# A change to a kernel

A Trainium2 kernel in Tile. Each change is traced through the code before it is run; then its result is given, and at the end why.

## The inputs

From the reference program:

~~~python
D_MODEL = 1024
BATCH = 1
SEQ = 1024
DEPTH = 1
N_META = 16
D_MIX = D_MODEL
D_SC = D_MIX // 2
D_CF = D_MIX - D_SC
N_GROUPS_SC = 8
N_GROUPS_CF = 8
SC_WIDTH = 3
CF_WIDTH = 31
D_IN = 3 * D_SC + 2 * D_CF
PEER_HEADS = 8
PEER_N_KEYS = 128
PEER_N_EXPERTS = PEER_N_KEYS * PEER_N_KEYS
PEER_D_KEY = 256
PEER_D_HALF = PEER_D_KEY // 2
PEER_TOPK = 16
PEER_CHUNK = 256
EPS = 1e-6
kernel_name = "hymba_conv_peer_block"
_drawn_inputs = setup_inputs
def setup_inputs(seed: int = 0) -> dict:
    key = jax.random.key(seed)
    ks = jax.random.split(key, 20)
    f32 = jnp.float32
    nrm = lambda k, shape, s: (jax.random.normal(k, shape, f32) * s)
    gain = lambda k, shape: 1.0 + 0.02 * jax.random.normal(k, shape, f32)
    return {
        "x": nrm(ks[0], (BATCH, SEQ, D_MODEL), 1.0),
        "meta_tokens": nrm(ks[1], (N_META, D_MODEL), 1.0),
        "norm_mix_g": gain(ks[2], (DEPTH, D_MODEL)),
        "w_in": nrm(ks[3], (DEPTH, D_MODEL, D_IN), D_MODEL ** -0.5),
        "sc_conv_w": nrm(ks[4], (DEPTH, SC_WIDTH, D_SC), SC_WIDTH ** -0.5),
        "cf_conv_w": nrm(ks[5], (DEPTH, CF_WIDTH, D_CF), CF_WIDTH ** -0.5),
        "cf_conv_b": nrm(ks[6], (DEPTH, D_CF), 0.02),
        "cf_ln_g": gain(ks[7], (DEPTH, D_CF)),
        "cf_ln_b": nrm(ks[8], (DEPTH, D_CF), 0.02),
        "out_norm_g_sc": gain(ks[9], (DEPTH, D_SC)),
        "out_norm_g_cf": gain(ks[10], (DEPTH, D_CF)),
        "w_out": nrm(ks[11], (DEPTH, D_MIX, D_MODEL), D_MIX ** -0.5),
        "norm_ffn_g": gain(ks[12], (DEPTH, D_MODEL)),
        "peer_w_q": nrm(ks[13], (DEPTH, D_MODEL, PEER_HEADS * PEER_D_KEY), D_MODEL ** -0.5),
        "peer_sub_keys": nrm(ks[14], (DEPTH, PEER_HEADS, 2, PEER_N_KEYS, PEER_D_HALF), PEER_D_HALF ** -0.5),
        "peer_u": nrm(ks[15], (DEPTH, PEER_N_EXPERTS, D_MODEL), D_MODEL ** -0.5),
        "peer_v": nrm(ks[16], (DEPTH, PEER_N_EXPERTS, D_MODEL), PEER_HEADS ** -0.5),
        "final_norm_g": gain(ks[17], (D_MODEL,)),
    }
def setup_inputs(seed=0):
    import zlib
    import numpy as np
    out = dict(_drawn_inputs(seed))
    spreads = {}
    factors = {'cf_ln_g': 8.695,
     'cf_ln_b': 9.595,
     'out_norm_g_sc': 10.845,
     'out_norm_g_cf': 9.925,
     'norm_ffn_g': 10.172,
     'final_norm_g': 8.335}
    for name, (base, spread) in spreads.items():
        noise = np.random.default_rng([zlib.crc32(name.encode()), seed]).standard_normal(out[name].shape)
        drawn = base * np.exp(spread * noise) if base else spread * noise
        out[name] = __import__('jax').numpy.asarray(drawn.astype(out[name].dtype))
    for name, factor in factors.items():
        out[name] = (out[name] * factor).astype(out[name].dtype)
    return out
~~~

## The kernel

This version passes the check below.

~~~python
import numpy as np
from contextlib import ExitStack
import concourse.bacc as bacc
import concourse.bass as bass
import concourse.tile as tile
from concourse import mybir
from concourse.bass_utils import run_bass_kernel_spmd
from concourse.masks import make_identity
F32 = mybir.dt.float32
F32R = mybir.dt.float32r
BF16 = mybir.dt.bfloat16
I32 = mybir.dt.int32
U16 = mybir.dt.uint16
AF = mybir.ActivationFunctionType
OP = mybir.AluOpType
AX = mybir.AxisListType
PSUM = bass.MemoryType.PSUM
DRAM = bass.MemoryType.DRAM
P = 128
D = 1024
KD = D // P
SEQ = 1024
META = 16
C = 512
SCW = 3
CFW = 31
HALO = CFW - 1
HEADS = 8
NK = 128
TOPK = 16
HK = HEADS * TOPK
EPS = 1e-6
NEG = -3.0e38
SLOTS = 64
ND = 5
NG = SEQ // P - ND
NT = ND + NG
GRP = 4
GB_T = 64
GB, LAG = 7, 5
AHEAD = range(1, NK, 8)
RATE = 0.7
BATCH = {7: 0, 11: 4, 13: 6, 15: 7}
STEP = 6
LEAD = 4
def segments(n):
    m = -(-n // 512)
    step = -(-n // m)
    step += step % 2
    return [slice(i, min(i + step, n)) for i in range(0, n, step)]
class Block:
    def __init__(self, ctx, tc, t):
        self.ctx, self.tc, self.nc, self.t = ctx, tc, tc.nc, t
        self.n = 0
        self.last = {}
        self.const = ctx.enter_context(self.pool("const", 1))
        self.small = ctx.enter_context(self.pool("small", 2))
        self.keep = ctx.enter_context(self.pool("keep", 1))
        self.ptr = ctx.enter_context(self.pool("ptr", 2, space=PSUM))
        self.pmm = ctx.enter_context(self.pool("pmm", 2, space=PSUM))
        self.pms = ctx.enter_context(self.pool("pms", 4, space=PSUM))
        self.dram = ctx.enter_context(self.pool("dram", 1, space=DRAM))
    def pool(self, name, bufs, right=False, **kw):
        self.n += 1
        if "space" not in kw:
            kw["reuse_waits"] = "tile"
        if right:
            kw["side"] = "right"
        return self.tc.tile_pool(name=f"{name}{self.n}", bufs=bufs, **kw)
    def name(self, s):
        self.n += 1
        return f"{s}_{self.n}"
    def tile(self, pool, shape, dt, tag, bufs=None):
        kw = {} if bufs is None else {"bufs": bufs}
        return pool.tile(shape, dt, tag=tag, name=self.name(tag), **kw)
    def constants(self):
        nc, t, const = self.nc, self.t, self.const
        self.ident = self.tile(const, [P, P], F32, "ident")
        make_identity(nc, self.ident)
        self.identb = self.tile(const, [P, P], BF16, "identb")
        nc.scalar.copy(self.identb, self.ident)
        self.ones = self.tile(const, [P, P], F32, "ones")
        nc.vector.memset(self.ones, 1.0 / C)
        nrow = SCW + CFW + 5
        with self.pool("vec", 1) as vec:
            rows = self.tile(vec, [P, C], F32, "rows")
            nc.scalar.dma_start(rows[0:SCW], t["sc_conv_w"][0])
            nc.scalar.dma_start(rows[SCW:SCW + CFW], t["cf_conv_w"][0])
            for i, k in enumerate(("cf_conv_b", "cf_ln_g", "cf_ln_b", "out_norm_g_sc", "out_norm_g_cf")):
                r = SCW + CFW + i
                nc.scalar.dma_start(rows[r:r + 1], t[k][0:1])
            self.cols = self.tile(const, [P, 4, nrow], F32, "cols")
            ps = self.tile(self.ptr, [P, 4, P], F32, "tr")
            for c in range(4):
                nc.tensor.transpose(ps[:, c, :nrow], rows[:nrow, c * P:(c + 1) * P], self.ident[:nrow, :nrow])
            nc.vector.tensor_copy(self.cols, ps[:, :, :nrow])
        self.h_d = self.tile(self.dram, [SEQ, D], F32, "hd")
        self.x_d = self.tile(self.dram, [NG * P, D], F32, "xd")
        self.p_d = self.tile(self.dram, [len(AHEAD), P, ND * P], F32, "pd")
        self.g_d = self.tile(self.dram, [NK // 2, NK, ND * P // GB_T, 2, GB_T], F32, "gd")
    def gain(self, pool, ap):
        g = self.tile(pool, [P, D], F32, "gain")
        self.nc.scalar.dma_start(g, ap.broadcast_to([P, D]))
        return g
    def rsqrt(self, out, ms, scale, n, pool, tag):
        nc = self.nc
        p = out.shape[0]
        a = self.tile(pool, [P, n], F32, tag + "a")[:p]
        nc.vector.tensor_scalar(a, ms, scale, EPS, op0=OP.mult, op1=OP.add)
        s = self.tile(pool, [P, n], F32, tag + "s")[:p]
        nc.scalar.activation(s, a, AF.Sqrt)
        nc.vector.reciprocal(s, s)
        nc.vector.tensor_tensor(a, a, s, op=OP.mult)
        nc.vector.tensor_tensor(a, a, s, op=OP.mult)
        nc.vector.tensor_scalar(a, a, -0.5, 1.5, op0=OP.mult, op1=OP.add)
        nc.vector.tensor_tensor(out, s, a, op=OP.mult)
    def row_norms(self, rows, g):
        nc, n = self.nc, len(rows)
        ss, r = (self.tile(self.small, [P, NT], F32, tag)[:, :n] for tag in ("ss", "rs"))
        if any(p < P for _, _, p in rows):
            nc.vector.memset(ss, 1.0)
        for i, (dst, src, p) in enumerate(rows):
            nc.scalar.activation(dst, src, AF.Square, accum_out=ss[:p, i:i + 1])
        self.rsqrt(r, ss, 1.0 / D, n, self.small, "rq")
        for i, (dst, src, p) in enumerate(rows):
            nc.vector.scalar_tensor_tensor(dst, src, r[:p, i:i + 1], g[:p], op0=OP.mult, op1=OP.mult)
    def split(self, hi, lo, src, scale=None, eng=None):
        nc = self.nc
        eng = eng or nc.vector
        if scale is None:
            nc.scalar.copy(hi, src)
            self.mark(eng.tensor_tensor(lo, src, hi.bitcast(F32), op=OP.subtract))
        else:
            nc.scalar.activation(hi, src, AF.Copy, scale=scale)
            nc.vector.scalar_tensor_tensor(lo, src, scale, hi.bitcast(F32), op0=OP.mult, op1=OP.subtract)
    def rows_to_T(self, dst, src, col, p=P):
        nc = self.nc
        hi, lo = dst
        for q in range(2):
            ps = self.tile(self.ptr, [P, 4, P], F32, "tr")
            for k in range(4):
                nc.tensor.transpose(ps[:, k, :p], src[:, (4 * q + k) * P:(4 * q + k + 1) * P], self.ident[:p, :p])
            self.split(hi[:, 4 * q:4 * q + 4, col:col + p], lo[:, 4 * q:4 * q + 4, col:col + p], ps[:, :, :p])
    def weight(self, src, pool=None, eng=None):
        a = src.shape[1]
        raw, hi, lo = (self.tile(pl, [P, D], dt, tag, bufs=2).rearrange("p (a b) -> p a b", a=a)
                       for pl, dt, tag in ((self.wst, F32, "wraw"), (pool or self.wst, F32R, "whi"),
                                           (pool or self.wst, F32R, "wlo")))
        with self.tc.high_priority(offset=400):
            self.nc.sync.dma_start(raw, src)
            self.split(hi, lo, raw, eng=eng)
        return hi, lo
    def mm3(self, ps, lhs, rhs, ks, first=True, final=True):
        (lh, ll), (rh, rl) = lhs, rhs
        n = len(ks)
        for i, (a, b) in enumerate(ks):
            self.nc.tensor.matmul(ps, lh(a), rh(b), start=first and i == 0, stop=False)
            self.nc.tensor.matmul(ps, lh(a), rl(b), start=False, stop=False)
            last = self.nc.tensor.matmul(ps, ll(a), rh(b), start=False, stop=final and i == n - 1)
        self.mark(last)
    def pair(self, pool, n, tag):
        return [self.tile(pool, [P, KD, n], F32R, tag + s) for s in ("hi", "lo")]
    def front(self, route_ctx):
        nc, t, cw = self.nc, self.t, self.cols
        V = nc.vector
        hi_pri = lambda: self.tc.high_priority(offset=400)
        N = META + SEQ
        segs = segments(N)
        acts_ctx = self.pool("acts", 1)
        acts = acts_ctx.__enter__()
        xT = self.pair(acts, N, "a")
        with self.pool("rows", 4) as rows:
            gmix = self.tile(rows, [P, D], F32, "gmix", bufs=1)
            nc.scalar.dma_start(gmix, t["norm_mix_g"][0:1].broadcast_to([P, D]))
            todo = [(t["meta_tokens"], META, 0)]
            todo += [(t["x"][0, i * P:(i + 1) * P], P, META + i * P) for i in range(NT)]
            for a, b in ((0, 2), (2, 5), (5, NT + 1)):
                batch = []
                for src, p, col in todo[a:b]:
                    xt = self.tile(rows, [P, D], F32, "x", bufs=NT + 1)[:p]
                    nc.sync.dma_start(xt, src)
                    batch.append((self.tile(rows, [P, D], F32, "xn")[:p], xt, p))
                self.row_norms(batch, gmix)
                for (xn, _, p), (_, _, col) in zip(batch, todo[a:b]):
                    self.rows_to_T(xT, xn, col, p)
        w_in = t["w_in"][0].rearrange("(k p) n -> p k n", p=P)
        def proj(blk, use):
            wh, wl = self.weight(w_in[:, :, blk * P:(blk + 1) * P])
            for s in segs:
                ps = self.tile(self.pms, [P, 512], F32, "ms")[:, :s.stop - s.start]
                self.mm3(ps, (lambda a: wh[:, a, :], lambda a: wl[:, a, :]),
                         (lambda b: xT[0][:, b, s], lambda b: xT[1][:, b, s]), [(k, k) for k in range(KD)])
                with hi_pri():
                    use(s, ps)
        with self.pool("conv", 1) as conv:
            cf = self.tile(conv, [P, 4, SEQ], F32, "cf")
            early_ctx = self.pool("early", 1, right=True)
            early = early_ctx.__enter__()
            sc = self.tile(early, [P, 4, SEQ], F32, "sc")
            us = {}
            def cf_proj(b):
                sg = self.tile(conv, [P, N], F32, "sg", bufs=2)
                proj(16 + b, lambda s, ps: nc.scalar.activation(sg[:, s], ps, AF.Sigmoid))
                u = us[b] = self.tile(early, [P, HALO + N], F32, "uz", bufs=2)
                V.memset(u[:, :HALO], 0.0)
                proj(12 + b, lambda s, ps: V.tensor_tensor(
                    u[:, HALO + s.start:HALO + s.stop], ps, sg[:, s], op=OP.mult))
            def cf_conv(b):
                y = cf[:, b, :]
                for k in range(CFW):
                    src = us[b][:, META + k:META + k + SEQ]
                    w = cw[:, b, SCW + k:SCW + k + 1]
                    if k == 0:
                        V.tensor_scalar(y, src, w, cw[:, b, SCW + CFW:SCW + CFW + 1], op0=OP.mult, op1=OP.add)
                    else:
                        V.scalar_tensor_tensor(y, src, w, y, op0=OP.mult, op1=OP.add)
            def short_conv(b):
                cg = self.tile(conv, [P, N], F32, "sg", bufs=2)
                proj(8 + b, lambda s, ps: nc.scalar.copy(cg[:, s], ps))
                z = self.tile(early, [P, SCW - 1 + N], F32, "z")
                V.memset(z[:, :SCW - 1], 0.0)
                proj(b, lambda s, ps: V.tensor_tensor(
                    z[:, SCW - 1 + s.start:SCW - 1 + s.stop], ps, cg[:, s], op=OP.mult))
                y = sc[:, b, :]
                with hi_pri():
                    for k in range(SCW):
                        src = z[:, META + k:META + k + SEQ]
                        w = cw[:, b, k:k + 1]
                        if k == 0:
                            V.tensor_scalar(y, src, w, None, op0=OP.mult)
                        else:
                            V.scalar_tensor_tensor(y, src, w, y, op0=OP.mult, op1=OP.add)
                def gated(s, ps):
                    a = max(s.start, META)
                    yv = y[:, a - META:s.stop - META]
                    V.tensor_tensor(yv, yv, ps[:, a - s.start:], op=OP.mult)
                proj(4 + b, gated)
            cf_proj(0)
            for b in range(4):
                if b < 3:
                    cf_proj(b + 1)
                short_conv(b)
                cf_conv(b)
            ys = self.pair(acts, N, "a")
            pq = self.tile(self.pms, [P, 512], F32, "ms")
            iw = SCW + CFW
            rs = self.tile(self.keep, [P, 2, NT], F32, "rscf")
            def to_ys(half, src):
                for b in range(4):
                    for s in segments(SEQ):
                        sq = self.tile(conv, [P, N], F32, "sg", bufs=2)
                        nc.scalar.square(sq[:, s], src[:, b, s])
                        for i in range(s.start // P, s.stop // P):
                            o = half * 64 + b * 16 + i
                            nc.tensor.matmul(pq[:, o:o + 1], sq[:, i * P:(i + 1) * P], self.ones[:, 0:1],
                                             start=True, stop=True)
                        self.split(ys[0][:, half * 4 + b, s], ys[1][:, half * 4 + b, s], src[:, b, s],
                                   cw[:, b, iw + 3 + half:iw + 4 + half])
                sm = self.tile(self.small, [P, NT], F32, "smt")
                V.tensor_reduce(sm, pq[:, half * 64:half * 64 + 64].rearrange("p (b i) -> p i b", b=4)[:, :NT, :],
                                axis=AX.X, op=OP.add)
                self.rsqrt(rs[:, half, :], sm, 1.0, NT, self.small, "rw")
            to_ys(0, sc)
            early_ctx.__exit__(None, None, None)
            right = self.ctx.enter_context(ExitStack())
            hp = right.enter_context(self.pool("h", 1, right=True))
            w_out = t["w_out"][0].rearrange("(k p) n -> p k n", p=P)
            hs = []
            for i in range(NT):
                h = self.tile(hp, [P, D], F32, f"h{i}")
                nc.sync.dma_start(h, t["x"][0, i * P:(i + 1) * P])
                hs.append(h)
            W = 256
            def project(half, cb, i, w):
                ps = self.tile(self.pmm, [P, 512], F32, "mm")[:, :W]
                sl = slice(i * P, (i + 1) * P)
                self.mm3(ps, (lambda a: ys[0][:, a, sl], lambda a: ys[1][:, a, sl]),
                         (lambda b: w[0][:, b, :], lambda b: w[1][:, b, :]),
                         [(4 * half + k, k) for k in range(4)])
                hv = hs[i][:, cb * W:(cb + 1) * W]
                V.scalar_tensor_tensor(hv, ps, rs[:, half, i:i + 1], hv, op0=OP.mult, op1=OP.add)
            def first_half():
                for cb in range(D // W):
                    w = self.weight(w_out[:, 0:4, cb * W:(cb + 1) * W])
                    for i in range(NT):
                        project(0, cb, i, w)
                        yield
            first = first_half()
            def beside(n):
                for _ in range(n):
                    next(first, None)
            beside(STEP)
            for s in segments(SEQ):
                n = s.stop - s.start
                pm = self.tile(self.pms, [P, 512], F32, "ms")[:, :n]
                for b in range(4):
                    nc.tensor.matmul(pm, self.ones, cf[:, b, s], start=b == 0, stop=b == 3)
                beside(STEP)
                for b in range(4):
                    V.tensor_tensor(cf[:, b, s], cf[:, b, s], pm, op=OP.subtract)
                pv = self.tile(self.pms, [P, 512], F32, "ms")[:, :n]
                for b in range(4):
                    sq = self.tile(conv, [P, N], F32, "sg", bufs=2)[:, :n]
                    nc.scalar.square(sq, cf[:, b, s])
                    nc.tensor.matmul(pv, self.ones, sq, start=b == 0, stop=b == 3)
                beside(STEP)
                rstd = self.tile(conv, [P, n], F32, "rstd")
                self.rsqrt(rstd, pv, 1.0, n, conv, "ln")
                for b in range(4):
                    y = cf[:, b, s]
                    V.tensor_tensor(y, y, rstd, op=OP.mult)
                    nc.scalar.activation(y, y, AF.Silu, bias=cw[:, b, iw + 2:iw + 3], scale=cw[:, b, iw + 1:iw + 2])
            to_ys(1, cf)
            for _ in first:
                pass
        more = right.enter_context(self.pool("more", 1, right=True))
        rows = right.enter_context(self.pool("rows2", 2, right=True))
        gffn = self.tile(rows, [P, D], F32, "gffn", bufs=1)
        nc.scalar.dma_start(gffn, t["norm_ffn_g"][0:1].broadcast_to([P, D]))
        w = [self.weight(w_out[:, 4:8, cb * W:(cb + 1) * W], more if cb < 2 else None) for cb in range(D // W)]
        def norm(tiles, nT, base):
            batch = [(self.tile(rows, [P, D], F32, "xn"), hs[i], P) for i in tiles]
            self.row_norms(batch, gffn)
            for i, (xn, _, _) in zip(tiles, batch):
                nc.sync.dma_start(self.h_d[i * P:(i + 1) * P], hs[i])
                if base:
                    nc.sync.dma_start(self.x_d[(i - base) * P:(i - base + 1) * P], xn)
                self.rows_to_T(nT, xn, (i - base) * P)
        for i in range(NT):
            for cb in range(D // W):
                project(1, cb, i, w[cb])
            if 0 < i <= ND:
                norm([i - 1], self.nT, 0)
        acts_ctx.__exit__(None, None, None)
        self.route = route_ctx.__enter__()
        nT_ctx = self.pool("nTg", 1)
        nT = [self.nT, self.pair(nT_ctx.__enter__(), NG * P, "m")]
        for i in range(ND, NT):
            norm([i], nT[1], ND)
        right.close()
        w_q = t["peer_w_q"][0].rearrange("(k p) n -> p k n", p=P)
        route = self.route
        scan_ctx = self.pool("scan", 2)
        scan = self.scan = scan_ctx.__enter__()
        self.iota16 = self.tile(route, [P, TOPK, HK], BF16, "iota16", bufs=1)
        nc.gpsimd.iota(self.iota16, pattern=[[1, TOPK], [0, HK]], base=0, channel_multiplier=0,
                       allow_small_or_imprecise_dtypes=True)
        self.kT = self.tile(scan, [P, 2 * HEADS, P], F32, "kT", bufs=1)
        keys = t["peer_sub_keys"][0].rearrange("h s n d -> n (h s) d")
        for q in range(2):
            kr = self.tile(self.wst, [P, D], F32, "wraw")
            krv = kr.rearrange("p (j d) -> p j d", j=8)
            nc.sync.dma_start(krv, keys[:, q * 8:(q + 1) * 8])
            for r in range(2):
                ps = self.tile(self.ptr, [P, 4, P], F32, "tr")
                for j in range(4):
                    nc.tensor.transpose(ps[:, j, :], krv[:, 4 * r + j, :], self.ident)
                nc.scalar.copy(self.kT[:, q * 8 + 4 * r:q * 8 + 4 * r + 4, :], ps)
        val = [self.tile(scan, [P, 2, HEADS, TOPK], F32, f"val{i}", bufs=1) for i in range(NT)]
        ind = [self.tile(route, [P, 2, HEADS, TOPK], U16, f"ind{i}", bufs=1) for i in range(NT)]
        best = [self.tile(route, [P, HEADS, TOPK], F32, f"best{i}", bufs=1) for i in range(NT)]
        slot = [self.tile(route, [P, HEADS, TOPK], U16, f"slot{i}", bufs=1) for i in range(NT)]
        runs = []
        for a, b in ((0, ND), (ND, NT)):
            m = -(-(b - a) // 4)
            cut = [a + (b - a) * z // m for z in range(m + 1)]
            runs += [(a, range(lo, hi)) for lo, hi in zip(cut, cut[1:])]
        for j in range(2 * HEADS):
            wh, wl = self.weight(w_q[:, :, j * P:(j + 1) * P], eng=nc.gpsimd)
            for base, idx in runs:
                n = len(idx) * P
                src = nT[base > 0]
                c0 = (idx[0] - base) * P
                ps = self.tile(self.pmm, [P, 512], F32, "mm")[:, :n]
                self.mm3(ps, (lambda a: wh[:, a, :], lambda a: wl[:, a, :]),
                         (lambda b: src[0][:, b, c0:c0 + n], lambda b: src[1][:, b, c0:c0 + n]),
                         [(a, a) for a in range(KD)])
                qT = self.tile(scan, [P, 512], F32, "qT")[:, :n]
                nc.scalar.copy(qT, ps)
                psc = self.tile(self.pms, [P, 512], F32, "ms").rearrange("p (i n) -> p i n", i=4)
                for m in range(len(idx)):
                    nc.tensor.matmul(psc[:, m, :], qT[:, m * P:(m + 1) * P], self.kT[:, j, :], start=True, stop=True)
                for m, i in enumerate(idx):
                    s2 = self.tile(scan, [P, NK], F32, "s2")
                    self.top16(val[i][:, j % 2, j // 2, :], ind[i][:, j % 2, j // 2, :], psc[:, m, :], s2)
                    if j in BATCH:
                        self.best_pairs(slice(BATCH[j], j // 2 + 1), val[i], best[i], slot[i])
                    if j == 2 * HEADS - 1 and i == 0:
                        first = self.experts((0, ind[0], best[0], slot[0]))
        scan_ctx.__exit__(None, None, None)
        nT_ctx.__exit__(None, None, None)
        return first, [(i, ind[i], best[i], slot[i]) for i in range(1, NT)]
    def top16(self, v, ix, s, s2):
        nc = self.nc
        nc.vector.max(v[:, 0:8], s)
        nc.vector.max_index(ix[:, 0:8], v[:, 0:8], s)
        nc.vector.match_replace(s2, v[:, 0:8], s, NEG)
        nc.vector.max(v[:, 8:16], s2)
        nc.vector.max_index(ix[:, 8:16], v[:, 8:16], s2)
    def best_pairs(self, hs, val, best, slot):
        V = self.nc.vector
        n = hs.stop - hs.start
        cand = self.tile(self.scan, [P, n, SLOTS], F32, "cand")
        v1, v2 = val[:, 0, hs], val[:, 1, hs]
        V.tensor_tensor(cand[:, :, 0:16], v1[:, :, 0:1].to_broadcast([P, n, 16]), v2, op=OP.add)
        for a, m, w, i0 in ((16, 3, 8, 1), (40, 4, 4, 4)):
            V.tensor_tensor(cand[:, :, a:a + m * w].rearrange("p h (i j) -> p h i j", i=m),
                            v1[:, :, i0:i0 + m].unsqueeze(3).to_broadcast([P, n, m, w]),
                            v2[:, :, 0:w].unsqueeze(2).to_broadcast([P, n, m, w]), op=OP.add)
        V.tensor_tensor(cand[:, :, 56:64], v1[:, :, 8:16], v2[:, :, 0:1].to_broadcast([P, n, 8]), op=OP.add)
        for h in range(n):
            s2 = self.tile(self.scan, [P, NK], F32, "s2")[:, :SLOTS]
            self.top16(best[:, hs.start + h, :], slot[:, hs.start + h, :], cand[:, h, :], s2)
    def experts(self, r, pool=None):
        nc = self.nc
        ti, ind, best, slot = r
        mk = lambda tag, dt=F32: self.tile(self.route, [P, HK], dt, tag, bufs=1)
        s = slot.rearrange("p h k -> p (h k)")
        V = nc.vector
        a, b = mk("ra", U16), mk("rb", U16)
        pi, pj = mk("pi"), mk("pj")
        V.tensor_scalar(a, s, 3, None, op0=OP.logical_shift_right)
        V.tensor_scalar(b, s, 2, None, op0=OP.logical_shift_right)
        V.tensor_scalar(pi, a, -1.0, 0.0, op0=OP.add, op1=OP.max)
        V.scalar_tensor_tensor(pi, b, -6.0, pi, op0=OP.add, op1=OP.max)
        V.scalar_tensor_tensor(pi, s, -48.0, pi, op0=OP.add, op1=OP.max)
        f, g = mk("rf"), mk("rg")
        V.tensor_scalar(a, s, 3, None, op0=OP.bitwise_and)
        V.scalar_tensor_tensor(pj, s, 56.0, a, op0=OP.is_lt, op1=OP.mult)
        V.tensor_scalar(a, s, 4, None, op0=OP.bitwise_and)
        V.scalar_tensor_tensor(f, s, 40.0, a, op0=OP.is_lt, op1=OP.mult)
        V.tensor_scalar(b, s, 8, None, op0=OP.bitwise_and)
        V.scalar_tensor_tensor(g, s, 16.0, b, op0=OP.is_lt, op1=OP.mult)
        V.tensor_tensor(pj, pj, f, op=OP.add)
        V.tensor_tensor(pj, pj, g, op=OP.add)
        lst = self.tile(self.route, [P, 2, TOPK, HEADS], BF16, "lst", bufs=1)
        nc.scalar.copy(lst.rearrange("p l m h -> p l h m"), ind)
        pos = self.tile(self.route, [P, 2, 1, HK], BF16, "pos", bufs=1)
        nc.scalar.copy(pos[:, 0, 0].rearrange("p (k h) -> p h k", h=HEADS), pi.rearrange("p (h k) -> p h k", h=HEADS))
        nc.scalar.copy(pos[:, 1, 0].rearrange("p (k h) -> p h k", h=HEADS), pj.rearrange("p (h k) -> p h k", h=HEADS))
        oh = self.tile(self.route, [P, 2 * TOPK, HK], BF16, "oh", bufs=1)
        for l in range(2):
            ol = oh[:, l * TOPK:(l + 1) * TOPK]
            V.tensor_tensor(ol, pos[:, l].to_broadcast([P, TOPK, HK]), self.iota16, op=OP.is_equal)
        ov = oh.rearrange("p m (k h) -> p m k h", h=HEADS)
        V.tensor_tensor(ov, ov, lst.rearrange("p l m h -> p (l m) h").unsqueeze(2).to_broadcast(
            [P, 2 * TOPK, TOPK, HEADS]), op=OP.mult)
        gate = self.tile(self.route, [P, HEADS, TOPK], F32, "gate")
        V.tensor_tensor(gate, best, best[:, :, 0:1].to_broadcast([P, HEADS, TOPK]), op=OP.subtract)
        nc.scalar.activation(gate, gate, AF.Exp)
        sm = self.tile(self.route, [P, HEADS], F32, "gsum")
        V.tensor_reduce(sm, gate, axis=AX.X, op=OP.add)
        V.reciprocal(sm, sm)
        out = self.tile(pool or self.route, [P, HK], F32, "gates", bufs=NG if pool else 2)
        V.tensor_tensor(out.rearrange("p (k h) -> p h k", h=HEADS), gate,
                        sm.unsqueeze(2).to_broadcast([P, HEADS, TOPK]), op=OP.mult)
        return ti, oh, out
    def token_experts(self, r):
        ti, oh, gate = self.experts(r, self.keep)
        ps = self.tile(self.pmm, [P, 512], F32, "mm")[:, :2 * HK].rearrange("p (l k) -> p l k", l=2)
        for l in range(2):
            for m in range(TOPK):
                self.nc.tensor.matmul(ps[:, l], self.identb, oh[:, l * TOPK + m], start=m == 0, stop=m == TOPK - 1)
        e = self.tile(self.keep, [P, 2, HK], F32, "e", bufs=NG)
        self.nc.scalar.copy(e, ps)
        return ti, e[:, 0], e[:, 1], gate
    def after(self, ins):
        last = self.last.get(ins.ins.engine)
        if last is not None:
            self.tc.add_manual_dep(ins.ins, last.ins.name, mybir.DependencyInfo(
                mybir.DependencyClass.NoSync, mybir.DependencyReason.DATA), reason="pace")
    def mark(self, ins):
        self.last[ins.ins.engine] = ins
        return ins
    def stream(self, routes):
        pend = []
        for issue, use in self.gather_steps(routes):
            pend.append(use)
            issue()
            if len(pend) > LAG:
                pend.pop(0)()
            yield
        for use in pend:
            use()
            yield
    def gather_steps(self, routes):
        for r in routes:
            w = []
            yield from self.gather_up(r, w)
            yield from self.gather_down(r, w)
    def gather_constants(self):
        self.gfin = self.tile(self.ga, [P, D], F32, "gfin", bufs=1)
        self.nc.scalar.dma_start(self.gfin, self.t["final_norm_g"].rearrange("(o d) -> o d", o=1).broadcast_to([P, D]))
    def fetch(self, table, ix):
        g = self.tile(self.gb, [P, D], F32, "g")
        self.nc.gpsimd.indirect_dma_start(out=g, out_offset=None, in_=self.t[table][0],
                                          in_offset=bass.IndirectOffsetOnAxis(ap=ix, axis=0))
        return g
    def gather_up(self, r, res):
        nc = self.nc
        ti, e1, e2, gate = r
        b = {}
        def setup():
            b["x"] = self.tile(self.ga, [P, D], F32, "row")
            nc.sync.dma_start(b["x"], self.x_d[(ti - ND) * P:(ti - ND + 1) * P])
            b["ix"] = self.tile(self.ga, [P, HK], I32, "ix")
            res.append(b["ix"])
            nc.vector.scalar_tensor_tensor(b["ix"], e1, float(NK), e2, op0=OP.mult, op1=OP.add)
            b["act"] = self.tile(self.ga, [P, HK], F32, "act")
        def step(k):
            def issue():
                if k == 0:
                    setup()
                b[k] = self.fetch("peer_u", b["ix"][:, k:k + 1])
            def use():
                ut = b.pop(k)
                self.after(nc.vector.scalar_tensor_tensor(ut, ut, 1.0, b["x"], op0=OP.mult, op1=OP.mult,
                                                          accum_out=b["act"][:, k:k + 1]))
                if k == HK - 1:
                    w = self.tile(self.ga, [P, HK], F32, "w")
                    nc.scalar.activation(w, b["act"], AF.Gelu_apprx_tanh)
                    nc.vector.tensor_tensor(w, w, gate, op=OP.mult)
                    res.append(w)
            return issue, use
        for k in range(HK):
            yield step(k)
    def gather_down(self, r, res):
        nc = self.nc
        ti = r[0]
        b = {}
        def step(k):
            def issue():
                if k == 0:
                    b["h"] = self.tile(self.ga, [P, D], F32, "row")
                    nc.sync.dma_start(b["h"], self.h_d[ti * P:(ti + 1) * P])
                b[k] = self.fetch("peer_v", res[0][:, k:k + 1])
            def use():
                self.after(nc.vector.scalar_tensor_tensor(b["h"], b.pop(k), res[1][:, k:k + 1], b["h"],
                                                          op0=OP.mult, op1=OP.add))
                if k == HK - 1:
                    self.finish(ti, b["h"])
            return issue, use
        for k in range(HK):
            yield step(k)
    def finish(self, ti, h):
        o = self.tile(self.ga, [P, D], F32, "row")
        self.row_norms([(o, h, P)], self.gfin)
        self.nc.sync.dma_start(self.t["out"][0, ti * P:(ti + 1) * P], o)
    def gate_matrix(self, nxt, routes):
        nc, V = self.nc, self.nc.vector
        W, X, B = 8, 5, GB_T
        with self.pool("gm", 2, right=True) as gm:
            iota = self.tile(gm, [P, NK], F32, "iota", bufs=1)
            nc.gpsimd.iota(iota, pattern=[[1, NK]], base=0, channel_multiplier=0,
                           allow_small_or_imprecise_dtypes=True)
            io = iota.unsqueeze(1).to_broadcast([P, W, NK])
            iob = self.tile(gm, [P, NK, X], BF16, "iob", bufs=1)
            nc.gpsimd.iota(iob, pattern=[[1, NK], [0, X]], base=0, channel_multiplier=0,
                           allow_small_or_imprecise_dtypes=True)
            ahead, due = self.hidden_ahead(gm), 0.0
            for _ in range(LEAD):
                next(ahead)
            for n in range(ND):
                _, oh, gate = nxt
                ps = self.tile(self.pms, [P, 512], F32, "ms").rearrange("p (i t) -> p i t", i=4)
                for l in range(2):
                    for m in range(TOPK):
                        nc.tensor.matmul(ps[:, l, :], oh[:, l * TOPK + m], self.identb,
                                         start=m == 0, stop=m == TOPK - 1)
                nc.tensor.transpose(ps[:, 2, :], gate, self.ident)
                if n < len(routes):
                    nxt = self.experts(routes[n])
                eT = self.tile(gm, [P, 3, P], F32, "eT")
                nc.scalar.copy(eT, ps[:, :3, :])
                e1b = self.tile(gm, [P, P], BF16, "e1b")
                nc.scalar.copy(e1b, ps[:, 0, :])
                for q in range(P // W):
                    if q * W % B == 0:
                        st = self.tile(gm, [P, NK, B], F32, "st")
                    tk = slice(W * q, W * q + W)
                    o2, o1 = (self.tile(gm, [P, W, NK], F32, s) for s in ("o2", "o1"))
                    V.tensor_tensor(o2, io, ps[:, 1, tk].unsqueeze(2).to_broadcast([P, W, NK]), op=OP.is_equal)
                    ob = self.tile(gm, [P, NK, X], BF16, "ob")
                    V.tensor_tensor(ob, iob, e1b[:, W * q:W * q + X].unsqueeze(1).to_broadcast([P, NK, X]),
                                    op=OP.is_equal)
                    for m in range(W):
                        c = W * q + m
                        if m < X:
                            nc.scalar.activation(o1[:, m, :], ob[:, :, m], AF.Copy, scale=eT[:, 2, c:c + 1])
                        else:
                            nc.gpsimd.tensor_scalar(o1[:, m, :], iota, eT[:, 0, c:c + 1], eT[:, 2, c:c + 1],
                                            op0=OP.is_equal, op1=OP.mult)
                    for z in range(W // 4):
                        pg = self.tile(self.pmm, [P, 512], F32, "mm").rearrange("p (t e) -> p t e", t=4)
                        for m in range(4):
                            nc.tensor.matmul(pg[:, m, :], o2[:, 4 * z + m, :], o1[:, 4 * z + m, :],
                                             start=True, stop=True)
                        c = (W * q + 4 * z) % B
                        nc.scalar.copy(st[:, :, c:c + 4].rearrange("p e t -> p t e"), pg)
                    due += RATE
                    while due >= 1:
                        next(ahead, None)
                        due -= 1
                    if (q + 1) * W % B == 0:
                        blk = (n * P + q * W) // B
                        for a in range(4):
                            nc.sync.dma_start(
                                self.g_d[a * 16:a * 16 + 16, :, blk].rearrange("c p b t -> p c (b t)"),
                                st[:, a * 32:a * 32 + 32, :].rearrange("p (c b) t -> p c (b t)", b=2))
            for _ in ahead:
                pass
    def load(self, table, c):
        r = self.tile(self.de, [P, D], F32, "raw", bufs=3)
        self.nc.sync.dma_start(r, self.t[table][0, c * NK:(c + 1) * NK])
        return r
    def prep_u(self, c, q):
        if q == 0:
            self.raw = self.load("peer_u", c)
        ps = self.tile(self.ptr, [P, 4, P], F32, "tr")
        for k in range(4):
            self.nc.tensor.transpose(ps[:, k, :], self.raw[:, (4 * q + k) * P:(4 * q + k + 1) * P], self.ident)
        uT = [self.tile(self.de, [P, 4, P], F32R, "u" + s, bufs=3) for s in ("hi", "lo")]
        self.split(*uT, ps)
        return uT
    def hidden(self, ps, uT, q, s):
        (hi, lo), (xh, xl) = uT, self.nT
        self.mm3(ps, (lambda a: hi[:, a, :], lambda a: lo[:, a, :]), (lambda b: xh[:, b, s], lambda b: xl[:, b, s]),
                 [(k, 4 * q + k) for k in range(4)], q == 0, q == 1)
    def hidden_ahead(self, pool):
        T = ND * P
        segs = segments(T)
        uT = self.prep_u(AHEAD[0], 0)
        for i, c in enumerate(AHEAD):
            pu = [self.tile(self.pms, [P, 512], F32, "ms")[:, :s.stop - s.start] for s in segs]
            for q in range(2):
                cur = uT
                for s, ps in zip(segs, pu):
                    self.hidden(ps, cur, q, s)
                    if q == 1:
                        p = self.tile(pool, [P, segs[0].stop], F32, "pa")[:, :s.stop - s.start]
                        self.nc.scalar.activation(p, ps, AF.Gelu_apprx_tanh)
                        self.nc.sync.dma_start(self.p_d[i, :, s], p)
                    if s is segs[0]:
                        if q == 0:
                            uT = self.prep_u(c, 1)
                        elif i + 1 < len(AHEAD):
                            uT = self.prep_u(AHEAD[i + 1], 0)
                    yield
    def dense(self, stream):
        nc, t, V = self.nc, self.t, self.nc.vector
        T = ND * P
        def advance(n):
            for _ in range(n):
                next(stream, None)
        de = self.de
        with self.pool("dn", 2, right=True) as dn:
            acc = self.tile(dn, [P, ND, D], F32, "acc", bufs=1)
            for i in range(ND):
                nc.sync.dma_start(acc[:, i, :], self.h_d[i * P:(i + 1) * P])
            segs = segments(T)
            pend = []
            def down(final=False):
                for i in range(ND):
                    for q in range(2):
                        po = self.tile(self.pms, [P, 512], F32, "ms")
                        tk, dd = slice(i * P, (i + 1) * P), slice(q * 512, (q + 1) * 512)
                        self.mm3(po, (lambda a: pend[a][0][:, tk], lambda a: pend[a][1][:, tk]),
                                 (lambda b: pend[b][2][:, dd], lambda b: pend[b][3][:, dd]),
                                 [(a, a) for a in range(GRP)])
                        self.mark(V.tensor_tensor(acc[:, i, dd], acc[:, i, dd], po, op=OP.add))
                        advance(1 + (i + q) % 3 // 2)
                    if final:
                        self.finish(i, acc[:, i, :])
            main = [c for c in range(NK) if c not in AHEAD]
            uT = [self.prep_u(main[0], q) for q in range(2)]
            for c in range(NK):
                if c % 2 == 0:
                    gg = self.tile(de, [P, T // GB_T, 2, GB_T], F32, "g")
                    nc.sync.dma_start(gg, self.g_d[c // 2])
                g = gg[:, :, c % 2, :]
                p = self.tile(dn, [P, T], F32, "p")
                ph, pl = (self.tile(dn, [P, T], F32R, "p" + s, bufs=GRP + 1) for s in ("hi", "lo"))
                def weigh(s):
                    pv = p[:, s].rearrange("p (b t) -> p b t", t=GB_T)
                    V.tensor_tensor(pv, pv, g[:, s.start // GB_T:s.stop // GB_T], op=OP.mult)
                    self.split(ph[:, s], pl[:, s], p[:, s])
                if c in AHEAD:
                    nc.sync.dma_start(p, self.p_d[AHEAD.index(c)])
                    for s in segs:
                        weigh(s)
                    advance(2)
                else:
                    main.pop(0)
                    pu = [self.tile(self.pmm, [P, 512], F32, "mm")[:, :s.stop - s.start] for s in segs]
                    for q in range(2):
                        for s, ps in zip(segs, pu):
                            self.hidden(ps, uT[q], q, s)
                            if q == 1:
                                nc.scalar.activation(p[:, s], ps, AF.Gelu_apprx_tanh)
                                weigh(s)
                                advance(1)
                        if main:
                            uT[q] = self.prep_u(main[0], q)
                        if q == 0:
                            advance(1)
                if len(pend) == GRP:
                    down()
                    pend = []
                vh, vl = (self.tile(dn, [P, D], F32R, "v" + s, bufs=GRP) for s in ("hi", "lo"))
                self.split(vh, vl, self.load("peer_v", c))
                pend.append((ph, pl, vh, vl))
            for _ in stream:
                pass
            down(True)
def body(tc, t):
    with ExitStack() as ctx:
        b = Block(ctx, tc, t)
        b.constants()
        b.nT = b.pair(ctx.enter_context(b.pool("nT", 1)), ND * P, "n")
        route_ctx = b.pool("route", 2)
        with b.pool("wst", 2, right=True) as b.wst:
            first, routes = b.front(route_ctx)
        b.de = ctx.enter_context(b.pool("de", 2, right=True))
        b.gate_matrix(first, routes[:ND - 1])
        gather = [b.token_experts(r) for r in routes[ND - 1:]]
        route_ctx.__exit__(None, None, None)
        b.ga = ctx.enter_context(b.pool("ga", 2))
        b.gb = ctx.enter_context(b.pool("gb", GB))
        b.gather_constants()
        b.last = {}
        b.dense(b.stream(gather))
_INS = ["x", "meta_tokens", "norm_mix_g", "w_in", "sc_conv_w", "cf_conv_w", "cf_conv_b", "cf_ln_g", "cf_ln_b",
        "out_norm_g_sc", "out_norm_g_cf", "w_out", "norm_ffn_g", "peer_w_q", "peer_sub_keys", "peer_u", "peer_v",
        "final_norm_g"]
def kernel(**inputs):
    nc = bacc.Bacc("TRN2", target_bir_lowering=False, num_devices=1)
    arrays, t = {}, {}
    for name in _INS:
        a = np.ascontiguousarray(inputs[name])
        arrays[f"in_{name}_dram"] = a
        t[name] = nc.dram_tensor(f"in_{name}_dram", a.shape, mybir.dt.from_np(a.dtype), kind="ExternalInput").ap()
    t["out"] = nc.dram_tensor("out_0_dram", (1, SEQ, D), F32, kind="ExternalOutput").ap()
    with tile.TileContext(nc) as tc:
        body(tc, t)
    r = run_bass_kernel_spmd(nc, [arrays], core_ids=[0])
    return r.results[0]["out_0_dram"]
~~~

## The check

Each version is built for the chip and then run in the instruction-level simulator with its race detector on. The run must end, and the outputs must be finite and agree with the reference within bounds. A version can fail by a data race, a semaphore race, a deadlock, NaN or inf, wrong values, a read of memory that it has not written, or a refusal by the build. The simulator fills memory that was never written with NaN and refuses most reads of bytes that still belong to an earlier tile. Tile gives a tile its slot at its first write; tiles of one tag take their slots in the order in which the code first writes them, while other ready work may be reordered; a deadlock over slots is found when the kernel is built.

## Change 1, to the kernel above

~~~diff
--- before.py
+++ after.py
@@ -43,6 +43,7 @@
 BATCH = {7: 0, 11: 4, 13: 6, 15: 7}
 STEP = 6
 LEAD = 4
+HEAD = 4
 def segments(n):
     m = -(-n // 512)
     step = -(-n // m)
@@ -114,13 +115,14 @@
         nc.vector.tensor_tensor(a, a, s, op=OP.mult)
         nc.vector.tensor_scalar(a, a, -0.5, 1.5, op0=OP.mult, op1=OP.add)
         nc.vector.tensor_tensor(out, s, a, op=OP.mult)
-    def row_norms(self, rows, g):
+    def row_norms(self, rows, g, pool):
         nc, n = self.nc, len(rows)
         ss, r = (self.tile(self.small, [P, NT], F32, tag)[:, :n] for tag in ("ss", "rs"))
         if any(p < P for _, _, p in rows):
             nc.vector.memset(ss, 1.0)
         for i, (dst, src, p) in enumerate(rows):
-            nc.scalar.activation(dst, src, AF.Square, accum_out=ss[:p, i:i + 1])
+            sq = self.tile(pool, [P, D], F32, "sq")[:p] if dst is src else dst
+            nc.scalar.activation(sq, src, AF.Square, accum_out=ss[:p, i:i + 1])
         self.rsqrt(r, ss, 1.0 / D, n, self.small, "rq")
         for i, (dst, src, p) in enumerate(rows):
             nc.vector.scalar_tensor_tensor(dst, src, r[:p, i:i + 1], g[:p], op0=OP.mult, op1=OP.mult)
@@ -169,7 +171,7 @@
         acts_ctx = self.pool("acts", 1)
         acts = acts_ctx.__enter__()
         xT = self.pair(acts, N, "a")
-        with self.pool("rows", 4) as rows:
+        with self.pool("rows", 2) as rows:
             gmix = self.tile(rows, [P, D], F32, "gmix", bufs=1)
             nc.scalar.dma_start(gmix, t["norm_mix_g"][0:1].broadcast_to([P, D]))
             todo = [(t["meta_tokens"], META, 0)]
@@ -179,8 +181,8 @@
                 for src, p, col in todo[a:b]:
                     xt = self.tile(rows, [P, D], F32, "x", bufs=NT + 1)[:p]
                     nc.sync.dma_start(xt, src)
-                    batch.append((self.tile(rows, [P, D], F32, "xn")[:p], xt, p))
-                self.row_norms(batch, gmix)
+                    batch.append((xt, xt, p))
+                self.row_norms(batch, gmix, rows)
                 for (xn, _, p), (_, _, col) in zip(batch, todo[a:b]):
                     self.rows_to_T(xT, xn, col, p)
         w_in = t["w_in"][0].rearrange("(k p) n -> p k n", p=P)
@@ -317,26 +319,26 @@
         rows = right.enter_context(self.pool("rows2", 2, right=True))
         gffn = self.tile(rows, [P, D], F32, "gffn", bufs=1)
         nc.scalar.dma_start(gffn, t["norm_ffn_g"][0:1].broadcast_to([P, D]))
-        w = [self.weight(w_out[:, 4:8, cb * W:(cb + 1) * W], more if cb < 2 else None) for cb in range(D // W)]
-        def norm(tiles, nT, base):
-            batch = [(self.tile(rows, [P, D], F32, "xn"), hs[i], P) for i in tiles]
-            self.row_norms(batch, gffn)
-            for i, (xn, _, _) in zip(tiles, batch):
-                nc.sync.dma_start(self.h_d[i * P:(i + 1) * P], hs[i])
-                if base:
-                    nc.sync.dma_start(self.x_d[(i - base) * P:(i - base + 1) * P], xn)
-                self.rows_to_T(nT, xn, (i - base) * P)
-        for i in range(NT):
+        w = [self.weight(w_out[:, 4:8, cb * W:(cb + 1) * W], more if cb < 3 else None) for cb in range(D // W)]
+        def norm(i):
+            nc.sync.dma_start(self.h_d[i * P:(i + 1) * P], hs[i])
+            self.row_norms([(hs[i], hs[i], P)], gffn, rows)
+            if i >= ND:
+                nc.sync.dma_start(self.x_d[(i - ND) * P:(i - ND + 1) * P], hs[i])
+        order = [*range(ND, NT), *range(ND)]
+        for n, i in enumerate(order):
             for cb in range(D // W):
                 project(1, cb, i, w[cb])
-            if 0 < i <= ND:
-                norm([i - 1], self.nT, 0)
+            norm(i)
+            if i > 0 and i < ND:
+                self.rows_to_T(self.nT, hs[i - 1], (i - 1) * P)
         acts_ctx.__exit__(None, None, None)
         self.route = route_ctx.__enter__()
         nT_ctx = self.pool("nTg", 1)
         nT = [self.nT, self.pair(nT_ctx.__enter__(), NG * P, "m")]
         for i in range(ND, NT):
-            norm([i], nT[1], ND)
+            self.rows_to_T(nT[1], hs[i], (i - ND) * P)
+        self.rows_to_T(self.nT, hs[ND - 1], (ND - 1) * P)
         right.close()
         w_q = t["peer_w_q"][0].rearrange("(k p) n -> p k n", p=P)
         route = self.route
@@ -366,6 +368,9 @@
             cut = [a + (b - a) * z // m for z in range(m + 1)]
             runs += [(a, range(lo, hi)) for lo, hi in zip(cut, cut[1:])]
         for j in range(2 * HEADS):
+            last = j == 2 * HEADS - 1
+            if last:
+                eT = self.key_bank()
             wh, wl = self.weight(w_q[:, :, j * P:(j + 1) * P], eng=nc.gpsimd)
             for base, idx in runs:
                 n = len(idx) * P
@@ -385,11 +390,12 @@
                     self.top16(val[i][:, j % 2, j // 2, :], ind[i][:, j % 2, j // 2, :], psc[:, m, :], s2)
                     if j in BATCH:
                         self.best_pairs(slice(BATCH[j], j // 2 + 1), val[i], best[i], slot[i])
-                    if j == 2 * HEADS - 1 and i == 0:
-                        first = self.experts((0, ind[0], best[0], slot[0]))
+                    if last and i == 0:
+                        with hi_pri():
+                            first = self.experts((0, ind[0], best[0], slot[0]))
         scan_ctx.__exit__(None, None, None)
         nT_ctx.__exit__(None, None, None)
-        return first, [(i, ind[i], best[i], slot[i]) for i in range(1, NT)]
+        return (eT, first), [(i, ind[i], best[i], slot[i]) for i in range(1, NT)]
     def top16(self, v, ix, s, s2):
         nc = self.nc
         nc.vector.max(v[:, 0:8], s)
@@ -544,9 +550,11 @@
             yield step(k)
     def finish(self, ti, h):
         o = self.tile(self.ga, [P, D], F32, "row")
-        self.row_norms([(o, h, P)], self.gfin)
+        self.row_norms([(o, h, P)], self.gfin, None)
         self.nc.sync.dma_start(self.t["out"][0, ti * P:(ti + 1) * P], o)
-    def gate_matrix(self, nxt, routes):
+    def key_bank(self):
+        return self.tile(self.pms, [P, 512], F32, "ms").rearrange("p (i t) -> p i t", i=4)
+    def gate_matrix(self, first, routes):
         nc, V = self.nc, self.nc.vector
         W, X, B = 8, 5, GB_T
         with self.pool("gm", 2, right=True) as gm:
@@ -561,8 +569,10 @@
             for _ in range(LEAD):
                 next(ahead)
             for n in range(ND):
-                _, oh, gate = nxt
-                ps = self.tile(self.pms, [P, 512], F32, "ms").rearrange("p (i t) -> p i t", i=4)
+                if n == 0:
+                    ps, (_, oh, gate) = first
+                else:
+                    ps, (_, oh, gate) = self.key_bank(), nxt
                 for l in range(2):
                     for m in range(TOPK):
                         nc.tensor.matmul(ps[:, l, :], oh[:, l * TOPK + m], self.identb,
@@ -575,28 +585,29 @@
                 e1b = self.tile(gm, [P, P], BF16, "e1b")
                 nc.scalar.copy(e1b, ps[:, 0, :])
                 for q in range(P // W):
-                    if q * W % B == 0:
-                        st = self.tile(gm, [P, NK, B], F32, "st")
-                    tk = slice(W * q, W * q + W)
-                    o2, o1 = (self.tile(gm, [P, W, NK], F32, s) for s in ("o2", "o1"))
-                    V.tensor_tensor(o2, io, ps[:, 1, tk].unsqueeze(2).to_broadcast([P, W, NK]), op=OP.is_equal)
-                    ob = self.tile(gm, [P, NK, X], BF16, "ob")
-                    V.tensor_tensor(ob, iob, e1b[:, W * q:W * q + X].unsqueeze(1).to_broadcast([P, NK, X]),
-                                    op=OP.is_equal)
-                    for m in range(W):
-                        c = W * q + m
-                        if m < X:
-                            nc.scalar.activation(o1[:, m, :], ob[:, :, m], AF.Copy, scale=eT[:, 2, c:c + 1])
-                        else:
-                            nc.gpsimd.tensor_scalar(o1[:, m, :], iota, eT[:, 0, c:c + 1], eT[:, 2, c:c + 1],
-                                            op0=OP.is_equal, op1=OP.mult)
-                    for z in range(W // 4):
-                        pg = self.tile(self.pmm, [P, 512], F32, "mm").rearrange("p (t e) -> p t e", t=4)
-                        for m in range(4):
-                            nc.tensor.matmul(pg[:, m, :], o2[:, 4 * z + m, :], o1[:, 4 * z + m, :],
-                                             start=True, stop=True)
-                        c = (W * q + 4 * z) % B
-                        nc.scalar.copy(st[:, :, c:c + 4].rearrange("p e t -> p t e"), pg)
+                    with self.tc.high_priority(offset=400 if n == 0 and q < HEAD else 0):
+                        if q * W % B == 0:
+                            st = self.tile(gm, [P, NK, B], F32, "st")
+                        tk = slice(W * q, W * q + W)
+                        o2, o1 = (self.tile(gm, [P, W, NK], F32, s) for s in ("o2", "o1"))
+                        V.tensor_tensor(o2, io, ps[:, 1, tk].unsqueeze(2).to_broadcast([P, W, NK]), op=OP.is_equal)
+                        ob = self.tile(gm, [P, NK, X], BF16, "ob")
+                        V.tensor_tensor(ob, iob, e1b[:, W * q:W * q + X].unsqueeze(1).to_broadcast([P, NK, X]),
+                                        op=OP.is_equal)
+                        for m in range(W):
+                            c = W * q + m
+                            if m < X:
+                                nc.scalar.activation(o1[:, m, :], ob[:, :, m], AF.Copy, scale=eT[:, 2, c:c + 1])
+                            else:
+                                nc.gpsimd.tensor_scalar(o1[:, m, :], iota, eT[:, 0, c:c + 1], eT[:, 2, c:c + 1],
+                                                op0=OP.is_equal, op1=OP.mult)
+                        for z in range(W // 4):
+                            pg = self.tile(self.pmm, [P, 512], F32, "mm").rearrange("p (t e) -> p t e", t=4)
+                            for m in range(4):
+                                nc.tensor.matmul(pg[:, m, :], o2[:, 4 * z + m, :], o1[:, 4 * z + m, :],
+                                                 start=True, stop=True)
+                            c = (W * q + 4 * z) % B
+                            nc.scalar.copy(st[:, :, c:c + 4].rearrange("p e t -> p t e"), pg)
                     due += RATE
                     while due >= 1:
                         next(ahead, None)
~~~

### Trace

1. Hunks in order.
- `HEAD = 4`: new constant.
- `row_norms` takes `pool`; when `dst is src` the Square output goes to a new [P, D] F32 tile, tag "sq".
- Pool "rows" 4 → 2 bufs; tag "xn" is dropped, `xt` is normalised in place.
- `w_out[:, 4:8]` weights: `more` for cb < 3, `wst` for cb = 3 only; tags "whi", "wlo", bufs=2.
- `norm(i)`: stores `hs[i]` to `h_d`, normalises in place, stores to `x_d` for i ≥ ND; order 5,6,7,0..4; `rows_to_T` calls moved.
- j = 15: `eT = self.key_bank()`, a "ms" tile of `pms` (4 PSUM slots); `experts` for tile 0 under `hi_pri`; return value reshaped.
- `finish` passes `None` as pool.
- `gate_matrix`: n = 0 uses the early bank; the q body sits under `high_priority`.

2. `row_norms`. In `front`, `batch.append((xt, xt, p))` holds one object twice, so `dst is src` is true. In `norm`, `(hs[i], hs[i], P)` likewise. "sq" is written by ScalarE and never read, so each slot is free once its write ends; batches of 2, 3, 4 rows rotate through 2 slots. The meta row has p = 16: `sq[:16]`, `ss[:16, 0:1]`, and the memset of `ss` still covers the rest. The final `scalar_tensor_tensor(dst, src, ...)` has output and input on exactly the same bytes. In `finish`, `o` is not `h`, so `self.tile(None, ...)` is never evaluated. Nothing breaks here.

3. "rows" pool. "x" keeps `bufs=NT + 1` = 9 for 9 rows; "gmix" 1; "sq" 2. Space falls from 9+1+4 to 9+1+2 tiles of 4 KiB. `rows_to_T(xT, xn, col, p)` reads `xt` after the in-place write, a dependency on one tile that Tile tracks.

4. The weights. `weight` allocates with `self.tile(pl, [P, D], dt, tag, bufs=2)` for tags "wraw" (in `wst`), "whi" and "wlo" (in `pool or self.wst`). The explicit `bufs=2` overrides the 1 of `self.pool("more", 1, right=True)`, so `more` has two "whi" slots and two "wlo" slots.
In the passing code: cb 0, 1 fill the two slots of `more`; cb 2, 3 fill the two of `wst`. Four pairs are live together, four slot pairs exist.
After the change: w[0], w[1], w[2] all ask `more`; w[3] asks `wst`. Three tiles of tag "whi" share two slots.

5. Can w[2] take a slot in time? Its first write is `nc.scalar.copy(hi, src)` in `split`. w[0] holds slot 0 and w[1] slot 1, since one tag is first written in code order. w[2] needs the release of w[0] (or w[1]), which follows all its readers. The readers of w[0] are the `mm3` matmuls of `project(1, 0, i, w[0])` for every i in 5,6,7,0,1,2,3,4. The question: can all eight cb = 0 projections finish before any cb = 2 projection starts?

6. The "mm" tiles. Each `project` takes `self.tile(self.pmm, [P, 512], F32, "mm")`, tag "mm", 2 banks, and its first write is the first matmul of `mm3`. Numbering in code order:
- #1 (i=5, cb=0), reads w[0].
- #2 (i=5, cb=1), reads w[1].
- #3 (i=5, cb=2): first matmul `matmul(ps, lh(a), rh(b))` with `rh = w[2][0][:, 0, :]`, so it needs w[2] hi written.
- #4 (i=5, cb=3), reads w[3].
- #5 (i=6, cb=0), reads w[0].
- #29 (i=4, cb=0), the last reader of w[0]; #30 the last of w[1].
Tiles of tag "mm" are first written in code order, so #5 through #30 come after the first write of #3. The cycle: w[2] write → release of w[0] → #5..#29 → first write of #3 → w[2] write. Through w[1] it is the same, with #6..#30. No reordering of other work opens it, and `high_priority(offset=400)` creates no slot. This is a deadlock over slots, certain on every schedule, of the kind found when the kernel is built.

7. Does a build refusal come ahead of it? Space: `more` still holds 2+2 tiles of 4 KiB; "rows2" swaps "xn" (2 bufs) for "sq" (2 bufs). No growth. Python names: `hi_pri` is defined in `front`; `first` was rebound earlier for the generator and is rebound at j = 15, i = 0; `body` unpacks `first, routes` and passes `(eT, first)`, unpacked as `ps, (_, oh, gate)`. `nxt` is set at n = 0 because `len(routes)` = 4; n = 4 uses the value from n = 3. Whether `high_priority` accepts `offset=0` is not in the printed lines and the verdict does not rest on it.

8. `norm` ordering. The DMA to `h_d` reads `hs[i]` before the in-place write; Tile orders that write after the read. `x_d` rows (i−5)·128 for i = 5, 6, 7 receive normalised data. `rows_to_T(self.nT, hs[i-1])` fires for i = 1..4, covering tiles 0..3 after their `norm`; tile 4 goes to column 512 after the loop; tiles 5..7 go to `nT[1]` columns 0, 128, 256. All of this precedes `right.close()`, and every column is covered.

9. The early bank. `key_bank()` is called at j = 15, but the tile gets its slot at its first write, the `ps[:, l, :]` matmul at n = 0 of `gate_matrix`. That write stands after the three `psc` tiles of j = 15 and after LEAD = 4 steps of `hidden_ahead`, which write two `pu` tiles (segments 320 + 320) and release them through the Gelu. That is the position the old allocation had, so the count of live "ms" tiles stays at most 3 of 4 around it.

10. Priority blocks. They shift scheduling only; `st` is still allocated at q = 0 and q = 8, stored at q = 7 and q = 15; engines and operands are unchanged, and GpSimd still reads only SBUF (`iota`, `eT`).

11. Weighing. Steps 2, 3, 8, 9 and 10 close. The one certain fault is in steps 4–6: three live weight pairs in two `more` slots, locked by the write order of "mm". It should show at build time, before any simulation, as a slot deadlock. The forecast is a deadlock.

Verdict before the run: it deadlocks (chance of passing: 3 in 100).

### Result

The version deadlocked.

~~~text
DeadlockException: Deadlock detected!
Tile whi_324_2927 (needed by I-2930, InstTensorCopy from kernel.py::133) is waiting for a slot of tag 'whi' of pool 'more314' (bufs=2); all of that tag's slots are held by whi_318_2915, whi_321_2921.
Tile wraw_426_3653 (needed by I-3654, InstDMACopy from kernel.py::355) is waiting for a slot of tag 'wraw' of pool 'wst23' (bufs=2); all of that tag's slots are held by wraw_323_2926, wraw_423_3639.
If the tiles on a line above must be live at the same time, raise bufs= for their tag or give some of them another tag.
  line 754, in kernel: with tile.TileContext(nc) as tc:
~~~

## Trying a fix

Steps 4 to 6 found this. whi_324_2927 is w[2]'s high half; whi_318_2915 and whi_321_2921, w[0] and w[1], hold both slots of more314. wraw_323_2926 is w[2]'s unsplit source. Four pairs need four slot pairs; `cb < 2` supplies them without adding space.

~~~diff
--- before.py
+++ after.py
@@ -320,5 +320,5 @@
         gffn = self.tile(rows, [P, D], F32, "gffn", bufs=1)
         nc.scalar.dma_start(gffn, t["norm_ffn_g"][0:1].broadcast_to([P, D]))
-        w = [self.weight(w_out[:, 4:8, cb * W:(cb + 1) * W], more if cb < 3 else None) for cb in range(D // W)]
+        w = [self.weight(w_out[:, 4:8, cb * W:(cb + 1) * W], more if cb < 2 else None) for cb in range(D // W)]
         def norm(i):
             nc.sync.dma_start(self.h_d[i * P:(i + 1) * P], hs[i])
~~~

w[0] and w[1] take the two slots of `more`, w[2] and w[3] the two of `wst`, so every projection can run in the order of the "mm" tiles, and each wraw slot is freed by its split. No pool grows. The in-place norms, the new tile order and the early bank stay. The remaining risk is a fault that the deadlock hid, in the early `experts` block or the priority blocks; their slot counts look unchanged, so passing is likely. Chance of passing: 90 in 100.

The patched version passed the check.

The run confirms that two pairs in `more` and two in `wst` suffice, and that no fault stood behind the deadlock in the simulator; the patched version was not run on a chip. The patch cures the fault. It gives up the third pair in `more`, hence the pair of slots in `wst` left free for later weights. The other place is `bufs=2` in `weight`, with a third "whi" and "wlo" slot in `more`.

## Why change 1 failed

A slot is released only after all readers of its tile, and tiles of one tag are first written in code order; both are Tile's rules for slots. The message prints the wait for the slot; the half of the cycle through tag "mm" follows from the code. What protected these lines before the change was `cb < 2`, which matched the `bufs=2` in `weight`.

On a chip. The build stops while the instructions are being ordered, so no program exists and nothing reaches a chip.

The trace in hindsight. Steps 4 to 6 decided it, and they hold: step 4 counted the pairs against the slots, and step 6 closed the cycle through the write order of "mm".

Step 7 left `offset=0` open because the deciding lines are not printed; the patched version keeps that call and passes, so it is accepted. The patched version also keeps the in-place norms, the reordered `norm` loop and the early `key_bank()`, which bears out steps 2, 3, 8, 9 and 10 in the simulator. The trace named no second fault, and none showed. It did not foresee the dependent 'wraw' wait.

To carry over. When a change moves another tile into a pool, count the tiles of each tag that a later loop keeps live together and compare with the `bufs=` given at the `tile()` call, which may sit in a helper such as `weight`. If the count exceeds the slots, test whether the write order of another tag blocks the release.
